# A change to a kernel

A Trainium2 kernel in raw Bass. Each change is traced through the code before it is run; then its result is given, and at the end why.

## The inputs

From the reference program:

~~~python
D_MODEL = 1024
BATCH = 1
SEQ = 256
DEPTH = 1
DEC_BATCH = 1
DEC_SEQ = 1024
PAST_LEN = 512
GRID_W = 64
HEAD_DIM = 128
N_HEADS = D_MODEL // HEAD_DIM
N_KV_HEADS = N_HEADS // 4
Q_BLOCK = 128
ROPE_THETA = 10000.0
ATTN_W = N_HEADS * HEAD_DIM
KV_W = N_KV_HEADS * HEAD_DIM
POOL_WINDOWS = (2, 4, 8, 16)
POOL_GROUPS = len(POOL_WINDOWS)
POOL_W = D_MODEL // 2
POOL_GC = POOL_W // POOL_GROUPS
IN_W = ATTN_W + 2 * KV_W + POOL_W + 2 * D_MODEL
N_EXP_GROUPS = 4
EXP_PER_GROUP = 4
N_EXPERTS = N_EXP_GROUPS * EXP_PER_GROUP
TOP_K = 2
D_EXPERT = 256
EPS = 1e-6
kernel_name = "hybrid_diffusion_prefix_gqa_pool_hiermoe_step"
_drawn_inputs = setup_inputs
def setup_inputs(seed: int = 0) -> dict:
    key = jax.random.key(seed)
    ks = jax.random.split(key, 26)
    f32 = jnp.float32
    nrm = lambda k, shape, s: jax.random.normal(k, shape, f32) * s
    return {
        'x_prompt': nrm(ks[0], (BATCH, SEQ, D_MODEL), 1.0),
        'x_sample': nrm(ks[1], (DEC_BATCH, DEC_SEQ, D_MODEL), 1.0),
        'cache_k': nrm(ks[2], (DEC_BATCH, DEPTH, PAST_LEN, N_KV_HEADS, HEAD_DIM), 1.0),
        'cache_v': nrm(ks[3], (DEC_BATCH, DEPTH, PAST_LEN, N_KV_HEADS, HEAD_DIM), 1.0),
        'c': nrm(ks[4], (DEC_BATCH, D_MODEL), 1.0),
        'c_ctx': nrm(ks[5], (D_MODEL,), 1.0),
        'norm1_g': 1.0 + nrm(ks[6], (DEPTH, D_MODEL), 0.02),
        'norm2_g': 1.0 + nrm(ks[7], (DEPTH, D_MODEL), 0.02),
        'w_ada': nrm(ks[8], (DEPTH, D_MODEL, 6 * D_MODEL), 0.5 * D_MODEL ** -0.5),
        'b_ada': nrm(ks[9], (DEPTH, 6 * D_MODEL), 0.02),
        'w_in': nrm(ks[10], (DEPTH, D_MODEL, IN_W), D_MODEL ** -0.5),
        'q_norm_g': 1.0 + nrm(ks[11], (DEPTH, HEAD_DIM), 0.02),
        'k_norm_g': 1.0 + nrm(ks[12], (DEPTH, HEAD_DIM), 0.02),
        'w_pool': nrm(ks[13], (DEPTH, POOL_GROUPS, POOL_GC, POOL_GC), POOL_GC ** -0.5),
        'pool_scale': 1.0 + nrm(ks[14], (DEPTH, POOL_W), 0.02),
        'w_branch_a': nrm(ks[15], (DEPTH, ATTN_W, D_MODEL), ATTN_W ** -0.5),
        'w_branch_b': nrm(ks[16], (DEPTH, POOL_W, D_MODEL), POOL_W ** -0.5),
        'w_out': nrm(ks[17], (DEPTH, D_MODEL, D_MODEL), D_MODEL ** -0.5),
        'w_router_group': nrm(ks[18], (DEPTH, D_MODEL, N_EXP_GROUPS), D_MODEL ** -0.5),
        'w_router_expert': nrm(ks[19], (DEPTH, D_MODEL, N_EXPERTS), D_MODEL ** -0.5),
        'w_exp_gate': nrm(ks[20], (DEPTH, N_EXPERTS, D_MODEL, D_EXPERT), D_MODEL ** -0.5),
        'w_exp_up': nrm(ks[21], (DEPTH, N_EXPERTS, D_MODEL, D_EXPERT), D_MODEL ** -0.5),
        'w_exp_down': nrm(ks[22], (DEPTH, N_EXPERTS, D_EXPERT, D_MODEL), D_EXPERT ** -0.5),
        'final_norm_g': 1.0 + nrm(ks[23], (D_MODEL,), 0.02),
    }
def setup_inputs(seed=0):
    import zlib
    import numpy as np
    out = dict(_drawn_inputs(seed))
    spreads = {}
    factors = {'cache_k': 8.0,
     'cache_v': 8.0,
     'norm1_g': 2.887,
     'norm2_g': 5.567,
     'q_norm_g': 8.0,
     'k_norm_g': 3.092,
     'pool_scale': 8.0,
     'final_norm_g': 2.902}
    for name, (base, spread) in spreads.items():
        noise = np.random.default_rng([zlib.crc32(name.encode()), seed]).standard_normal(out[name].shape)
        drawn = base * np.exp(spread * noise) if base else spread * noise
        out[name] = __import__('jax').numpy.asarray(drawn.astype(out[name].dtype))
    for name, factor in factors.items():
        out[name] = (out[name] * factor).astype(out[name].dtype)
    return out
~~~

## The kernel

This version passes the check below. Parts that the changes do not touch are left out, as marked.

~~~python
from collections import namedtuple
from contextlib import ExitStack
import numpy as np
import concourse.bass as bass
from concourse import mybir
ALU = mybir.AluOpType
ACT = mybir.ActivationFunctionType
AX = mybir.AxisListType
F32 = mybir.dt.float32
F32R = mybir.dt.float32r
I32 = mybir.dt.int32
P = 128
D = 1024
CTX, LAT, PAST = 256, 1024, 512
TOK = CTX + LAT
TILES = TOK // P
CTX_TILES = CTX // P
KC = D // P
HEADS, KV, HD = 8, 2, 128
GRP = HEADS // KV
KEYS = TOK + PAST
KEY_TILES = KEYS // P
LAT_KEYS = LAT + PAST
EG, EPG, NE, FE = 4, 4, 16, 256
# ... lines 25 to 27 left out
PAIR = 2 * P
QUAD = 32
N_ADA = 6 * D // PAIR
GROUPS = [(0, 512), (512, 512), (1024, 256)]
# ... lines 32 to 35 left out
HALF = TILES // 2
# ... lines 37 to 43 left out
        self.eng, self.sem, self.n, self.extra = eng, sem, 0, 0
    def step(self, ins):
        ins.then_inc(self.sem, 1)
        self.n += 1
        self.eng.wait_ge(self.sem, self.extra + self.n)
    def enter(self, i, per):
        self.start, self.per, self.extra = self.n, per, i * per
# ... lines 51 to 53 left out
def build(nc, io, last_block=99):
    with ExitStack() as ctx:
        base = (nc.sbuf_base + 31) // 32 * 32
        def at(name, shape, dt, off):
            return nc.alloc_sbuf_tensor_at(name, shape, dt, offset=base + off)
        early = []
        passed = nc.alloc_semaphore("passed")
        def sem(name):
            early.append(nc.alloc_semaphore(name))
            return early[-1]
        KB = 1024
        RA, RHL, RKV, RW, RS, RC = 0, 40 * KB, 120 * KB, 176 * KB, 200 * KB, 205 * KB
        psum = ctx.enter_context(nc.psum_tensor("psum", [P, 4096], F32))
# ... lines 67 to 71 left out
        ident = small("ident", [P, P])
# ... lines 73 to 91 left out
        h_hi = at("h_hi", [P, KC, TOK], F32R, RHL)
        h_lo = at("h_lo", [P, KC, TOK], F32R, RHL + 40 * KB)
        xt = at("xt", [P, TILES, D], F32, RA)
        xnT = at("xnT", [P, KC, TOK], F32, RKV)
        ada = [at(f"ada{j}", [P, KC, PAIR], F32, RKV + (40 + 8 * j) * KB) for j in range(2)]
# ... lines 97 to 104 stand in the diff
        sq_junk = at("sq_junk", [P, D], F32, RHL)
# ... lines 106 to 112 left out
        qT = at("qT", [P, HEADS, TOK], F32, RA)
# ... lines 114 to 118 left out
        kT_hi = at("kT_hi", [P, KV, KEYS], F32R, RKV)
# ... lines 120 to 132 stand in the diff
        XP_PAIRS, GATE_PAIRS, Q_PAIRS = 2, 8, 4
        G0, Q0, K0, V0 = 2, 10, 14, 15
        N_PAIRS = 16
        def pass_wait(pool):
            pool.sem_inc(passed, 1)
        par_sets = (0, 1536)
        AUX = (3072, 3584)
# ... lines 140 to 149 stand in the diff
                sp.dma_start(cc[:], io["cvec"]).then_inc(s["c_in"], 16)
# ... lines 151 to 204 left out
                load_w(V0)
# ... lines 206 to 220 stand in the diff
            @block.tensor
            def _(pe):
# ... lines 223 to 324 left out
                def sums(n, j):
                    pe.wait_ge(s[f"sq_r{j}"], n + 1)
                    for t in range(TILES):
                        a = par_sets[j] + TOK + t
                        mm = pe.matmul(psum[:, a:a + 96], sq[j][:, t * P:(t + 1) * P], ones[:, 0:96], start=True, stop=True)
                    mm.then_inc(s["ss_mm"], 1)
                def spread(n, j):
                    pe.wait_ge(s["rt_r"], 2 * n + j + 1)
                    pe.wait_ge(s["rs_out"], 2 * (2 * n + j))
                    for t in range(TILES):
                        a = par_sets[j] + TOK + t * P if t < CTX_TILES else AUX[0] + (t - CTX_TILES) * P
                        mm = pe.transpose(psum[:, a:a + P], rt[:, t:t + 1].broadcast_to([P, P]), ident[:])
                    mm.then_inc(s["rs_mm"], 1)
                def hooks(n, j):
                    return {2: lambda: sums(n, j), 5: lambda: spread(n, j)}
                with pe.Fori(0, Q_PAIRS) as i:
# ... lines 341 to 360 stand in the diff
                    act.wait_ge(s["xT_ps"], t + 1)
# ... lines 362 to 380 left out
                def split(n, j):
                    act.wait_ge(s["w_in0"], 16 * (n + 1))
                    act.wait_ge(s[f"mm{j}"], n)
                    nc.scalar.copy(w_hi[j][:], w_raw[:, :, j * P:(j + 1) * P]).then_inc(s[f"w_hi{j}"], 1)
# ... lines 385 to 442 left out
                    root(4, j)
# ... lines 444 to 461 stand in the diff
            def _(pool):
                def split(n, j):
                    pool.wait_ge(s[f"w_hi{j}"], n + 1)
                    nc.gpsimd.tensor_tensor(w_lo[j][:], w_raw[:, :, j * P:(j + 1) * P], w_hi[j][:], ALU.subtract).then_inc(s[f"w_lo{j}"], 1)
# ... lines 466 to 479 left out
                for j in range(2):
# ... lines 481 to 489 stand in the diff
            def _(dve):
# ... lines 491 to 638 left out
                with dve.Fori(0, Q_PAIRS) as i:
                    own.enter(i, 24)
                    for j in range(2):
# ... lines 642 to 644 left out
                        dve.sem_inc(s["q_fin"], 1)
                    own.leave(Q_PAIRS)
# ... lines 647 to 673 stand in the diff
        H_LO_POOL = (3, 7)
# ... lines 675 to 680 left out
        SCALE = HD ** -0.5
# ... lines 682 to 687 stand in the diff
            qt = u - 8 * kv
# ... lines 689 to 696 stand in the diff
            return 4 * x.u + g
        def banks_scored(x, g):
# ... lines 699 to 706 stand in the diff
                    after(x, g)
                    if g < GRP - 1:
                        head(x, g + 1)
                if n is not None:
# ... lines 711 to 726 stand in the diff
                        own.enter(i, per)
# ... lines 728 to 730 left out
                    if own:
# ... lines 732 to 748 stand in the diff
                sp.wait_ge(s["a_fill"], 16 * (TILES + 2))
            @block.tensor
            def _(pe):
                def head(x, g):
# ... lines 753 to 771 left out
                def block_(x, g):
# ... lines 773 to 783 left out
                def tail(x):
                    for c in range(x.keys // P)[-3:]:
# ... lines 786 to 793 stand in the diff
                        pe.matmul(o, sq_hi[:, g, :], kT_lo[:, x.kv, 0:CTX], start=False, stop=False)
                        mm = pe.matmul(o, sq_lo[:, g, :], kT_hi[:, x.kv, 0:CTX], start=False, stop=True)
# ... lines 796 to 803 stand in the diff
                        mm.then_inc(s["c_turned"], 1)
                def short_value(z):
                    x = short[z]
                    pe.wait_ge(s["c_pv_out"], z)
                    for c, copied in enumerate(("c_out_a", "c_out_d")):
# ... lines 809 to 815 stand in the diff
                    act.wait_ge(s["a_neg_max"], 4 * x.u + g + 1)
                    if g == 0 and (not isinstance(x.u, int) or x.u > 1):
                        for b in range(3):
                            act.wait_ge(s[f"a_turned{b}"], 4 * x.u - 4)
                    nc.scalar.activation(prob[x.par][:, g, 0:x.keys], psum[:, SC:SC + x.keys], ACT.Exp, bias=nmax[:, x.par, g:g + 1],
                                         scale=SCALE, accum_out=esum[:, x.par, g:g + 1]).then_inc(s["a_exped"], 1)
                def block_(x, g):
# ... lines 823 to 827 left out
                def tail(x):
# ... lines 829 to 831 left out
                def short_score(z):
# ... lines 833 to 837 left out
                def short_turn(z):
                    act.wait_ge(s["c_turned"], 2 * z + 1)
                    nc.scalar.copy(sprobT[0][:], psum[:, TC[0]:TC[0] + 512]).then_inc(s["c_out_a"], 1)
                def short_value(z):
                    x = short[z]
# ... lines 843 to 849 stand in the diff
                    if not isinstance(x.u, int) or x.u > 1:
# ... lines 851 to 856 left out
                    nc.gpsimd.tensor_tensor(q_lo[x.par][:], q, q_hi[x.par][:], ALU.subtract).then_inc(s["a_q_lo_r"], 1)
                def head(x, g):
# ... lines 859 to 878 stand in the diff
                def head(x, g):
                    for b in range(3):
                        dve.wait_ge(s["a_scored"], banks_scored(x, g) + b + 1)
                        ins = nc.vector.reduce_max(rmax[:, b:b + 1], psum[:, SC + 512 * b:SC + 512 * (b + 1)], AX.X)
                    own.step(ins)
                    own.step(nc.vector.reduce_max(rmax[:, 3:4], rmax[:, 0:3], AX.X))
                    nc.vector.tensor_scalar(nmax[:, x.par, g:g + 1], rmax[:, 3:4], -SCALE, None, ALU.mult).then_inc(s["a_neg_max"], 1)
                def block_(x, g):
# ... lines 887 to 889 left out
                def after(x, g):
# ... lines 891 to 894 left out
                def short_score(z):
# ... lines 896 to 899 left out
                def short_norm(z):
                    dve.wait_ge(s["c_exped"], GRP * (z + 1))
                    dve.wait_ge(s["c_normed"], z)
                    own.step(nc.vector.reciprocal(short_inv[:], short_sum[:]))
                    nc.vector.tensor_tensor(sprob[:], sprob[:], short_inv[:].unsqueeze(2).broadcast_to([P, GRP, CTX]), ALU.mult).then_inc(s["c_normed"], 1)
# ... lines 905 to 911 stand in the diff
            @block.sync
# ... lines 913 to 939 stand in the diff
                    else:
# ... lines 941 to 945 left out
            def _(pe):
                def product(o, w_h, w_l, j, a_hi, a_lo, k0, k1, sem_, ready=None, hooks={}):
# ... lines 948 to 956 left out
                    mm.then_inc(sem_, 1)
# ... lines 958 to 973 stand in the diff
                    branches(i + 1, 0)
                    branches(i + 1, 1)
                def merged_ready(k):
# ... lines 977 to 987 left out
                def out(n, j, ready=None, hooks={}):
                    pe.wait_ge(s[f"m_wo_hi{j}"], n + 1)
# ... lines 990 to 998 stand in the diff
                    out(i + 1, 1, hooks={3: lambda: turn(i + 1, 0)})
                turn(3, 1)
            @block.scalar
# ... lines 1002 to 1015 stand in the diff
                def split_wo(n, j):
# ... lines 1017 to 1023 stand in the diff
                for k in range(KC):
                    act.wait_ge(s["m_merged"], k + 1)
                    nc.scalar.copy(h_hi[:, k, :], merged[:, k, :]).then_inc(s["m_mg_hi"], 1)
                def out(n, j, more=True):
                    act.wait_ge(s[f"m_mmO{j}"], n + 1)
                    for q, (g, w) in enumerate(STREAMS):
                        nc.scalar.mul(ost[j][:, g:g + w], psum[:, par_sets[j] + g:par_sets[j] + g + w],
                                      gate1[:, 2 * j + q:2 * j + q + 1]).then_inc(s[f"m_ost_r{j}"], 1)
                    if more:
                        split_wo(n + 1, j)
# ... lines 1034 to 1048 left out
            def _(pool):
                def split_wm(n, j):
                    pool.wait_ge(s[f"m_wm_hi{j}"], n + 1)
                    nc.gpsimd.tensor_tensor(wm_lo[j][:], wm_raw[:, :, j * P:(j + 1) * P], wm_hi[j][:], ALU.subtract).then_inc(s[f"m_wm_lo{j}"], 1)
# ... lines 1053 to 1059 stand in the diff
                def split_wo(n, j):
                    pool.wait_ge(s[f"m_wo_hi{j}"], n + 1)
                    nc.gpsimd.tensor_tensor(wo_lo[j][:], wo_raw[:, :, j * P:(j + 1) * P], wo_hi[j][:], ALU.subtract).then_inc(s[f"m_wo_lo{j}"], 1)
# ... lines 1063 to 1071 left out
            def _(dve):
                own = Tally(dve, s["m_dve_c"])
                for k in range(KC):
# ... lines 1075 to 1095 stand in the diff
                for k in range(KC):
                    if k not in H_LO_POOL:
                        dve.wait_ge(s["m_mg_hi"], k + 1)
                        nc.vector.tensor_tensor(h_lo[:, k, :], merged[:, k, :], h_hi[:, k, :], ALU.subtract).then_inc(s["m_mg_lo_d"], 1)
                dve.wait_ge(s["m_x_in"], 16)
                with dve.Fori(0, 4) as i:
                    for j in range(2):
                        for q, (g, w) in enumerate(GROUPS):
                            dve.wait_ge(s["m_o_turn"], 6 * i + 3 * j + q + 1)
                            bank = AUX[(3 * j + q) % 2]
                            v = x1[:, g // P:(g + w) // P, bass.ds((2 * i + j) * P, P)]
# ... lines 1107 to 1112 stand in the diff
        route = at("route", [P, ROUTE_W], F32, RHL + 72 * KB)
        r_at = [RKV + 48 * KB]
        def routed(name, shape, dt=F32):
# ... lines 1116 to 1134 left out
        sums = routed("sums", [P, NE, NE])
# ... lines 1136 to 1287 left out
                nc.gpsimd.tensor_copy(before_r[:], tabs["before"]).then_inc(s["r_tabs"], 1)
# ... lines 1289 to 1812 left out
def kernel(**inputs):
# ... lines 1814 to 1817 left out
    arrays = layouts({name: _np.asarray(a) for name, a in inputs.items()})
# ... lines 1819 to 1829 stand in the diff
~~~

## The check

Each version is built for the chip and then run in the instruction-level simulator with its race detector on. The run must end, and the outputs must be finite and agree with the reference within bounds. A version can fail by a data race, a semaphore race, a deadlock, NaN or inf, wrong values, a read of memory that it has not written, or a refusal by the build. The simulator fills memory that was never written with NaN and refuses most reads of bytes that still belong to an earlier tile. The race detector takes semaphore waits and drains, with what follows from them, as order. Queue order serves between TensorE's matmuls and transposes, except in the row-tile case below; on another engine it does not order a compute instruction's write after an earlier compute instruction's read, whatever the distance. It also counts as data races, when nothing orders them, two engines on one PSUM bank and 32-partition quadrant, reads included; two matmuls from different row tiles of one tiling mode into one bank and quadrant; and two Pool instructions in which different Q7 cores both read or both write the same 16 partitions, the cores being counted from each operand's start partition. A wait on an engine's compute instruction covers its earlier compute instructions. Most reads of SBUF or PSUM bytes last written under another tensor's name are refused, padding included.

## Change 1, to the kernel above

~~~diff
--- before.py
+++ after.py
@@ -97,8 +97,9 @@
         ada_raw = [at(f"ada_raw{j}", [P, KC, PAIR], F32, RHL + o * KB) for j, o in enumerate((20, 60, 30, 70))]
         ada_first_buf = ada + ada_raw + ada
         w_raw = at("w_raw", [P, KC, PAIR], F32, RW)
-        w_hi = [at(f"w_hi{j}", [P, KC, P], F32R, RW + (8 + 8 * j) * KB) for j in range(2)]
-        w_lo = [at(f"w_lo{j}", [P, KC, P], F32R, RW + (12 + 8 * j) * KB) for j in range(2)]
+        v_hi = at("v_hi", [P, 2, KC, P], F32R, RW + 8 * KB)
+        v_lo = at("v_lo", [P, 2, KC, P], F32R, RW + 16 * KB)
+        w_hi, w_lo = ([v[:, j] for j in range(2)] for v in (v_hi, v_lo))
         stage = at("stage", [P, TOK], F32, RS)
         cs32 = at("cs32", [P, KC, QUAD], F32, RS)
         sel = at("sel", [P, QUAD], F32, RS + KB)
@@ -120,13 +121,14 @@
         kT_lo = at("kT_lo", [P, KV, KEYS], F32R, RKV + 14 * KB)
         vals = at("vals", [P, KEY_TILES, KV * HD], F32, RKV + 28 * KB)
         kraw = [stage, at("kraw1", [P, TOK], F32, RKV + 40 * KB)]
-        vraw = [stage, at("vraw1", [P, TOK], F32, RHL)]
+        sq_hi = at("sq_hi", [P, GRP, P], F32R, RW)
+        sq_lo = at("sq_lo", [P, GRP, P], F32R, RW + 2 * KB)
         kc_raw = at("kc_raw", [P, KV, PAST], F32, RHL + 8 * KB)
         s = {}
         for n in ("eps_r x_ss rs_used consts rope wpool_in icnt_in x_sq x_scaled xT_ps xT_outa xT_outd c_in c_sig c_silu fa_mm fa_rows fa_turn fa_mods ada_mm0 ada_mm1 ada_rows0 ada_rows1 ada_turn mods_r0 mods_r1 ada_in0 ada_in1 "
                   "mods_b h_raw h_hi_r h_lo_r w_in0 w_hi0 w_hi1 w_lo0 w_lo1 mm0 mm1 ps_free0 ps_free1 pad0 xp_in xp_used "
                   "d_done gate_r0 gate_r1 gate_st0 gate_st1 py_ps py_out py_st sq_r0 sq_r1 ss_mm rt_sq rt_r rs_mm rs_out q_raw q_sin q_cos q_fin "
-                  "k_fin k_hi k_lo kout v_raw vout v_ps v_out_a v_out_d cache_in cache_hi cache_lo dve_c").split():
+                  "k_fin k_hi k_lo kout vout v_mm v_out_a v_out_d cache_in cache_hi cache_lo sq_first dve_c").split():
             s[n] = sem("b1_" + n)
         x_in = [sem(f"x_in{t}") for t in range(TILES)]
         ada_first = [sem(f"ada_first{b}") for b in range(8)]
@@ -140,10 +142,8 @@
         ROWS_AT = AUX[0]
         FIRST = (0, 4, 1, 5, 2, 6, 3, 7)
         X_BUFS = 4
-        def v_chunk(n):
-            j, (g, w) = n // 3, GROUPS[n % 3]
-            return (vals[:, g // P:(g + w) // P, j * HD:(j + 1) * HD],
-                    psum[:, AUX[n % 2]:AUX[n % 2] + w].rearrange("p (t d) -> p t d", d=P))
+        def v_pair(p):
+            return vals[:, 2 * p:2 * p + 2, :].rearrange("p t n -> p (t n)"), psum[:, 512 * p:512 * (p + 1)]
         with nc.Block() as block:
             @block.sync
             def _(sp):
@@ -206,15 +206,14 @@
                 for j in range(2):
                     sp.wait_ge(s["q_raw"], HEADS + j + 1)
                     sp.dma_start(io["out_k"][j], kraw[j][:, 0:CTX]).then_inc(s["kout"], 16)
-                for j in range(2):
-                    sp.wait_ge(s["v_raw"], j + 1)
-                    if j == 1:
-                        sp.dma_start(kc_raw[:], io["cache_k"]).then_inc(s["cache_in"], 16)
-                        sp.wait_ge(s["k_fin"], 2)
-                        sp.dma_start(vals[:, TILES:KEY_TILES, :], io["cache_v"]).then_inc(s["cache_in"], 16)
-                    sp.dma_start(io["out_v"][j], vraw[j][:, 0:CTX]).then_inc(s["vout"], 16)
                 sp.wait_ge(s["kout"], 32)
-                sp.wait_ge(s["vout"], 32)
+                sp.wait_ge(s["k_lo"], 2)
+                sp.dma_start(vals[:, TILES:KEY_TILES, :], io["cache_v"]).then_inc(s["cache_in"], 16)
+                sp.wait_ge(s["v_out_a"], 1)
+                sp.dma_start(io["out_v"].rearrange("(t p) n -> p t n", p=P), vals[:, 0:CTX_TILES, :]).then_inc(s["vout"], 16)
+                sp.wait_ge(s["v_mm"], TILES)
+                sp.dma_start(kc_raw[:], io["cache_k"]).then_inc(s["cache_in"], 16)
+                sp.wait_ge(s["vout"], 16)
                 for j in range(2):
                     sp.wait_ge(s[f"gate_st{j}"], 16 * GATE_PAIRS)
                 sp.wait_ge(s["cache_in"], 32)
@@ -341,20 +340,26 @@
                     project(i + Q0, 1, hooks=hooks(i, 0))
                     project(i + Q0 + 1, 0, hooks=hooks(i, 1))
                 project(K0, 1, hooks=hooks(4, 0))
-                project(V0, 0, hooks=hooks(4, 1))
-                project(V0, 1)
+                def v_tile(t):
+                    o = psum[:, t * KV * HD:(t + 1) * KV * HD]
+                    h = slice(t * P, (t + 1) * P)
+                    for k in range(KC):
+                        pe.matmul(o, h_hi[:, k, h], v_hi[:, :, k, :], start=(k == 0), stop=False)
+                        pe.matmul(o, h_hi[:, k, h], v_lo[:, :, k, :], start=False, stop=False)
+                        mm = pe.matmul(o, h_lo[:, k, h], v_hi[:, :, k, :], start=False, stop=(k == KC - 1))
+                    mm.then_inc(s["v_mm"], 1)
                 for j in range(2):
-                    pe.wait_ge(s["v_raw"], j + 1)
-                    for q, (g, w) in enumerate(GROUPS):
-                        n = 3 * j + q
-                        if n == 0:
-                            pe.wait_ge(s["rs_out"], 20)
-                        if n >= 2:
-                            pe.wait_ge(s["v_out_d" if n % 2 else "v_out_a"], n // 2)
-                        for r in range(w // P):
-                            mm = pe.transpose(psum[:, AUX[n % 2] + r * P:AUX[n % 2] + (r + 1) * P],
-                                              vraw[j][:, g + r * P:g + (r + 1) * P], ident[:])
-                        mm.then_inc(s["v_ps"], 1)
+                    pe.wait_ge(s[f"w_hi{j}"], V0 + 1)
+                    pe.wait_ge(s[f"w_lo{j}"], V0 + 1)
+                pe.wait_ge(s["ps_free0"], V0)
+                for t in range(TILES):
+                    if t == 6:
+                        pe.wait_ge(s["ps_free1"], V0)
+                    v_tile(t)
+                    if t == 1:
+                        sums(4, 1)
+                    if t == 3:
+                        spread(4, 1)
             @block.scalar
             def _(act):
                 def act_out(t):
@@ -444,18 +449,11 @@
                 for j in range(2):
                     act.wait_ge(s["k_fin"], j + 1)
                     nc.scalar.copy(kT_hi[:, j, 0:TOK], kraw[j][:]).then_inc(s["k_hi"], 1)
-                act.wait_ge(s["k_lo"], 2)
-                act.wait_ge(s["kout"], 32)
-                for j in range(2):
-                    act.wait_ge(s[f"mm{j}"], V0 + 1)
-                    if j == 1:
-                        act.wait_ge(s["mm1"], V0 + 1)
-                    nc.scalar.copy(vraw[j][:], psum[:, par_sets[j]:par_sets[j] + TOK]).then_inc(s["v_raw"], 1)
                 act.wait_ge(s["q_fin"], HEADS)
                 act.wait_ge(s["k_fin"], 2)
-                for n in range(0, 6, 2):
-                    act.wait_ge(s["v_ps"], n + 1)
-                    nc.scalar.copy(*v_chunk(n)).then_inc(s["v_out_a"], 1)
+                for p in range(0, HALF, 2):
+                    act.wait_ge(s["v_mm"], 2 * p + 2)
+                    nc.scalar.copy(*v_pair(p)).then_inc(s["v_out_a"], 1)
                 act.wait_ge(s["cache_in"], 32)
                 nc.scalar.copy(kT_hi[:, :, TOK:KEYS], kc_raw[:]).then_inc(s["cache_hi"], 1)
             @block.gpsimd
@@ -481,9 +479,14 @@
                     split(V0, j)
                     pool.wait_ge(s["q_sin"], HEADS + j + 1)
                     nc.gpsimd.tensor_tensor(kraw[j][:, CTX:TOK], kraw[j][:, CTX:TOK], cos[:], ALU.mult).then_inc(s["q_cos"], 1)
+                pool.wait_ge(s["q_fin"], HEADS)
                 for j in range(2):
                     pool.wait_ge(s["k_hi"], j + 1)
                     nc.gpsimd.tensor_tensor(kT_lo[:, j, 0:TOK], kraw[j][:], kT_hi[:, j, 0:TOK], ALU.subtract).then_inc(s["k_lo"], 1)
+                pool.wait_ge(s["w_lo1"], N_PAIRS)
+                nc.gpsimd.tensor_copy(sq_hi[:], qT[:, 0:GRP, 0:P]).then_inc(s["sq_first"], 1)
+                pool.wait_ge(s["sq_first"], 1)
+                nc.gpsimd.tensor_tensor(sq_lo[:], qT[:, 0:GRP, 0:P], sq_hi[:], ALU.subtract).then_inc(s["sq_first"], 1)
                 pool.wait_ge(s["cache_hi"], 1)
                 nc.gpsimd.tensor_tensor(kT_lo[:, :, TOK:KEYS], kc_raw[:], kT_hi[:, :, TOK:KEYS], ALU.subtract).then_inc(s["cache_lo"], 1)
             @block.vector
@@ -647,27 +650,33 @@
                 for j in range(2):
                     norm_rope(4, j, kraw[j][:], lambda a, b: kraw[j][a:b, CTX:TOK])
                     dve.sem_inc(s["k_fin"], 1)
-                for n in range(1, 6, 2):
-                    dve.wait_ge(s["v_ps"], n + 1)
-                    nc.vector.tensor_copy(*v_chunk(n)).then_inc(s["v_out_d"], 1)
+                dve.wait_ge(s["k_lo"], 2)
+                for p in range(1, HALF, 2):
+                    dve.wait_ge(s["v_mm"], 2 * p + 2)
+                    nc.vector.tensor_copy(*v_pair(p)).then_inc(s["v_out_d"], 1)
         if last_block == 1:
             return dict(vals=vals, qT=qT, kT_hi=kT_hi, kT_lo=kT_lo, mods=mods)
         nc.clear_and_free_semaphores(early)
         nc.all_engine_barrier()
-        pool_hi = at("pool_hi", [P, 4, TOK], F32R, RKV)
-        pool_lo = at("pool_lo", [P, 4, TOK], F32R, RKV + 20 * KB)
-        pool_raw = at("pool_raw", [P, 4, TOK], F32, RKV + 20 * KB)
-        KM = KC + 4
-        wm_hi = [at(f"wm_hi{j}", [P, KM, P], F32R, RKV + (42 + 12 * j) * KB) for j in range(2)]
-        wm_lo = [at(f"wm_lo{j}", [P, KM, P], F32R, RKV + (48 + 12 * j) * KB) for j in range(2)]
-        wm_raw = at("wm_raw", [P, KM, PAIR], F32, RW + 12 * KB)
+        early.clear()
+        POOL_AT = (44, 49, 54, 68)
+        pool_hi = [at(f"pool_hi{k}", [P, TOK], F32R, RHL + (24 + 5 * k) * KB) for k in range(4)]
+        pool_lo = [at(f"pool_lo{k}", [P, TOK], F32R, RHL + POOL_AT[k] * KB) for k in range(4)]
+        pool_raw = [at(f"pool_raw{k}", [P, TOK], F32, RHL + POOL_AT[k] * KB) for k in range(4)]
+        wb_raw = [at(f"wb_raw{b}", [P, 4, P], F32, RW + (12 + 2 * b) * KB) for b in range(3)]
+        wb_lo = [at(f"wb_lo{b}", [P, 4, P], F32R, RW + (12 + 2 * b) * KB) for b in range(3)]
+        wb_hi = [at(f"wb_hi{b}", [P, 4, P], F32R, RW + (18 + 2 * b) * KB) for b in range(3)]
+        gbuf = [stage, at("gbuf1", [P, TOK], F32, RHL + 73 * KB)]
+        wm_raw = at("wm_raw", [P, KC, PAIR], F32, RW)
+        wm_hi = [at(f"wm_hi{j}", [P, KC, P], F32R, RW + (8 + 4 * j) * KB) for j in range(2)]
+        wm_lo = [at(f"wm_lo{j}", [P, KC, P], F32R, RW + (16 + 4 * j) * KB) for j in range(2)]
         merged = at("merged", [P, KC, TOK], F32, RA)
-        wo_raw = at("wo_raw", [P, KC, PAIR], F32, RW + 12 * KB)
-        wo_hi = [at(f"wo_hi{j}", [P, KC, P], F32R, RKV + (42 + 8 * j) * KB) for j in range(2)]
-        wo_lo = [at("wo_lo0", [P, KC, P], F32R, RKV + 46 * KB), at("wo_lo1", [P, KC, P], F32R, RW + 20 * KB)]
-        ost = [stage, at("ost1", [P, TOK], F32, RKV)]
+        wo_raw = at("wo_raw", [P, KC, PAIR], F32, RKV)
+        wo_hi = [at(f"wo_hi{j}", [P, KC, P], F32R, RKV + (8 + 4 * j) * KB) for j in range(2)]
+        wo_lo = [at(f"wo_lo{j}", [P, KC, P], F32R, RKV + (16 + 4 * j) * KB) for j in range(2)]
+        ost = [stage, at("ost1", [P, TOK], F32, RKV + 24 * KB)]
         x1 = at("x1", [P, TILES, D], F32, RA)
-        for n in ("wm_in wm_hi0 wm_hi1 wm_lo0 wm_lo1 at_hi at_lo_d at_lo_p pl_in pl_hi pl_lo ga_in0 ga_in1 gb_in mmA mmB a_out b_out merged "
+        for n in ("wm_in wm_hi0 wm_hi1 wm_lo0 wm_lo1 at_hi at_lo_d at_lo_p ga_in bg_in0 bg_in1 mmA a_out merged "
                   "mg_hi mg_lo_d mg_lo_p wo_in wo_hi0 wo_hi1 wo_lo0 wo_lo1 mmO0 mmO1 ost_r0 ost_r1 o_turn o_add "
                   "x_in dve_c act_c").split():
             s["m_" + n] = sem("b3_" + n)
@@ -682,6 +691,8 @@
         for n in ("q_hi_r q_lo_r scored neg_max exped normed turned0 turned1 turned2 t_out0 t_out1 t_out2 "
                   "pv0 pv1 pv2 pv_unit pv_out dve_c fill zero").split():
             s["a_" + n] = sem("b2_" + n)
+        for n in "pl_in pl_hi pl_lo w_in0 w_in1 w_in2 w_hi w_lo gb_in0 gb_in1 mm out st0 st1".split():
+            s["g_" + n] = sem("b2_pool_" + n)
         for n in "q_hi q_lo scored neg_max exped normed turned out_a out_d pv pv_out".split():
             s["c_" + n] = sem("b2_short_" + n)
         def latent(u, kv):
@@ -689,8 +700,6 @@
             return Unit(u, kv, (qt + CTX_TILES) * P, None, LAT_KEYS, CTX)
         units = [latent(u, u // 8)._replace(par=u % 2) for u in range(16)]
         short = [Unit(z, z // 2, z % 2 * P, 0, CTX, 0) for z in range(4)]
-        sq_hi = at("sq_hi", [P, GRP, P], F32R, RW)
-        sq_lo = at("sq_lo", [P, GRP, P], F32R, RW + 2 * KB)
         sprob = at("sprob", [P, GRP, CTX], F32, RW + 4 * KB)
         sprobT = [at(f"sprobT{c}", [P, GRP * P], F32, RW + (8 + 2 * c) * KB) for c in range(2)]
         def uses(x, g):
@@ -699,8 +708,9 @@
             return 12 * x.u + 3 * g
         def chunks(x, g):
             return range(3 * g, 3 * g + 3)
+        FILLS = [((), ()), ((), range(0, 4)), (range(4, 7), range(7, 11)), (range(11, 14), range(14, 18)), (range(18, 21), range(21, 24))]
         def over_units(eng, head, block_, after, tail, own=None, per=0, short_score=lambda z: None, short_norm=lambda z: None,
-                       short_turn=lambda z: None, short_value=lambda z: None):
+                       short_turn=lambda z: None, short_value=lambda z: None, fill=lambda f: None, ready=lambda: None, merge_weights=lambda: None, settled=lambda: None):
             def step(w, x, n):
                 for g in range(GRP):
                     block_(w, g)
@@ -711,16 +721,26 @@
                     head(n, 0)
                 tail(w)
             for g in range(GRP + 1):
-                head(units[g // GRP], g % GRP)
+                if g < GRP:
+                    head(units[0], g)
                 if g:
                     short_turn(g - 1)
+                for f in FILLS[g][0]:
+                    fill(f)
+                if g:
+                    short_value(g - 1)
                 if g < GRP:
                     short_score(g)
                     after(units[0], g)
-                if g:
-                    short_value(g - 1)
-                if g < GRP:
                     short_norm(g)
+                else:
+                    pass
+                if g == 0:
+                    ready()
+                for f in FILLS[g][1]:
+                    fill(f)
+            head(units[1], 0)
+            settled()
             for kv in range(KV):
                 with eng.Fori(0, 3) as i:
                     if own:
@@ -732,17 +752,41 @@
                         own.leave(3)
                 for u in ((7, 8) if kv == 0 else (15,)):
                     step(units[u - 1], units[u], units[u + 1] if u < 15 else None)
+                if kv == 0:
+                    merge_weights()
             for g in range(GRP):
                 block_(units[15], g)
             tail(units[15])
-        SS, TC, SV = 1536, (2560, 3072), 3584
+        SS, TC, SV = 1536, (1536, 2048), 2560
+        FILL_PS = (3072, 3584)
         def turned_out(eng, copy, x, g, b, m):
             eng.wait_ge(s[f"a_turned{b}"], m + 1)
             copy(probT[b][g % 2][:], psum[:, TP + 512 * b:TP + 512 * b + 512]).then_inc(s[f"a_t_out{b}"], 1)
         with nc.Block() as block:
             @block.sync
             def _(sp):
-                sp.dma_start(wm_raw[:], io["w_merge"][0]).then_inc(s["m_wm_in"], 16)
+                for k in range(4):
+                    sp.dma_start(pool_raw[k][:], io["poolT"][k]).then_inc(s["g_pl_in"], 16)
+                def load_wb(c):
+                    sp.dma_start(wb_raw[c % 3][:], io["w_merge"][c // 2, :, KC:KC + 4, c % 2 * P:(c % 2 + 1) * P]).then_inc(s[f"g_w_in{c % 3}"], 16)
+                def load_gb(c):
+                    sp.dma_start(gbuf[c % 2][:], io["gates"][KC + c]).then_inc(s[f"g_gb_in{c % 2}"], 16)
+                for c in range(3):
+                    load_wb(c)
+                for c in range(2):
+                    load_gb(c)
+                for c in range(KC):
+                    sp.wait_ge(s["g_out"], 3 * (c + 1))
+                    sp.dma_start(io["gates"][KC + c], gbuf[c % 2][:]).then_inc(s[f"g_st{c % 2}"], 16)
+                    if c + 3 < KC:
+                        load_wb(c + 3)
+                    if c + 2 < KC:
+                        sp.wait_ge(s[f"g_st{c % 2}"], 16 * (c // 2 + 1))
+                        load_gb(c + 2)
+                for j in range(2):
+                    sp.wait_ge(s[f"g_st{j}"], 16 * KC // 2)
+                sp.wait_ge(s["c_turned"], 8)
+                sp.dma_start(wm_raw[:], io["w_merge"][0, :, 0:KC, :]).then_inc(s["m_wm_in"], 16)
                 sp.wait_ge(s["a_zero"], 1)
                 for t in range(TILES + 2):
                     sp.dma_start(io["y_sum"][t * P:(t + 1) * P, :], stage[:, 0:D]).then_inc(s["a_fill"], 16)
@@ -786,8 +830,10 @@
                         values(x, c)
                 def short_score(z):
                     x = short[z]
-                    pe.wait_ge(s["c_q_lo"], z + 1)
-                    pe.wait_ge(s["c_exped"], GRP * z)
+                    if z:
+                        pe.wait_ge(s["c_q_lo"], z)
+                        pe.wait_ge(s["c_out_a"], z)
+                        pe.wait_ge(s["c_out_d"], z)
                     for g in range(GRP):
                         o = psum[:, SS + CTX * g:SS + CTX * (g + 1)]
                         pe.matmul(o, sq_hi[:, g, :], kT_hi[:, x.kv, 0:CTX], start=True, stop=False)
@@ -796,8 +842,6 @@
                     mm.then_inc(s["c_scored"], 1)
                 def short_turn(z):
                     pe.wait_ge(s["c_normed"], z + 1)
-                    pe.wait_ge(s["c_out_a"], z)
-                    pe.wait_ge(s["c_out_d"], z)
                     for c in range(2):
                         for h in range(GRP):
                             mm = pe.transpose(psum[:, TC[c] + h * P:TC[c] + (h + 1) * P], sprob[:, h, c * P:(c + 1) * P], ident[:])
@@ -809,7 +853,28 @@
                         pe.wait_ge(s[copied], z + 1)
                         mm = pe.matmul(psum[:, SV:SV + 512], vals[:, c, x.kv * HD:(x.kv + 1) * HD], sprobT[c][:], start=(c == 0), stop=(c == 1))
                     mm.then_inc(s["c_pv"], 1)
-                over_units(pe, head, block_, lambda x, g: None, tail, short_score=short_score, short_turn=short_turn, short_value=short_value)
+                def fill(f):
+                    c, (g, w) = f // 3, GROUPS[f % 3]
+                    if f == 0:
+                        pe.wait_ge(s["g_pl_hi"], 4)
+                        pe.wait_ge(s["g_pl_lo"], 4)
+                    if f % 3 == 0:
+                        pe.wait_ge(s["g_w_hi"], c + 1)
+                        pe.wait_ge(s["g_w_lo"], c + 1)
+                    if f >= 2:
+                        pe.wait_ge(s["g_out"], f - 1)
+                    for k in range(4):
+                        for w_, b in ((wb_hi, pool_hi), (wb_hi, pool_lo), (wb_lo, pool_hi)):
+                            mm = pe.matmul(psum[:, FILL_PS[f % 2]:FILL_PS[f % 2] + w], w_[c % 3][:, k, :], b[k][:, g:g + w],
+                                           start=(k == 0 and b is pool_hi and w_ is wb_hi), stop=(k == 3 and w_ is wb_lo))
+                    mm.then_inc(s["g_mm"], 1)
+                def settled():
+                    pe.wait_ge(s["c_out_a"], 4)
+                    pe.wait_ge(s["c_out_d"], 4)
+                    pe.wait_ge(s["c_pv_out"], 4)
+                    pe.wait_ge(s["g_out"], 3 * KC)
+                over_units(pe, head, block_, lambda x, g: None, tail, short_score=short_score, short_turn=short_turn, short_value=short_value,
+                           fill=fill, settled=settled)
             @block.scalar
             def _(act):
                 def head(x, g):
@@ -843,7 +908,26 @@
                     act.wait_ge(s["c_pv"], z + 1)
                     nc.scalar.copy(qT[:, x.kv * GRP:(x.kv + 1) * GRP, x.tok:x.tok + P],
                                    psum[:, SV:SV + 512].rearrange("p (h n) -> p h n", n=P)).then_inc(s["c_pv_out"], 1)
-                over_units(act, head, block_, lambda x, g: None, tail, short_score=short_score, short_turn=short_turn, short_value=short_value)
+                def split_wb(c):
+                    act.wait_ge(s[f"g_w_in{c % 3}"], 16 * (c // 3 + 1))
+                    if c >= 3:
+                        act.wait_ge(s["g_mm"], 3 * (c - 2))
+                    nc.scalar.copy(wb_hi[c % 3][:], wb_raw[c % 3][:]).then_inc(s["g_w_hi"], 1)
+                def ready():
+                    act.wait_ge(s["g_pl_in"], 64)
+                    for k in range(4):
+                        nc.scalar.copy(pool_hi[k][:], pool_raw[k][:]).then_inc(s["g_pl_hi"], 1)
+                    for c in range(2):
+                        split_wb(c)
+                def fill(f):
+                    if f % 3 == 0 and f // 3 + 2 < KC:
+                        split_wb(f // 3 + 2)
+                def merge_weights():
+                    act.wait_ge(s["m_wm_in"], 16)
+                    for j in range(2):
+                        nc.scalar.copy(wm_hi[j][:], wm_raw[:, :, j * P:(j + 1) * P]).then_inc(s[f"m_wm_hi{j}"], 1)
+                over_units(act, head, block_, lambda x, g: None, tail, short_score=short_score, short_turn=short_turn, short_value=short_value,
+                           fill=fill, ready=ready, merge_weights=merge_weights)
             @block.gpsimd
             def _(pool):
                 def split(x):
@@ -859,20 +943,18 @@
                     if g == 0:
                         split(x)
                 def short_score(z):
+                    if z == 0:
+                        return
                     x = short[z]
                     pool.wait_ge(s["c_scored"], z)
                     q = qT[:, x.kv * GRP:(x.kv + 1) * GRP, x.tok:x.tok + P]
                     nc.gpsimd.tensor_copy(sq_hi[:], q).then_inc(s["c_q_hi"], 1)
-                    pool.wait_ge(s["c_q_hi"], z + 1)
+                    pool.wait_ge(s["c_q_hi"], z)
                     nc.gpsimd.tensor_tensor(sq_lo[:], q, sq_hi[:], ALU.subtract).then_inc(s["c_q_lo"], 1)
-                def short_value(z):
-                    if z == len(short) - 1:
-                        pool.wait_ge(s["m_wm_in"], 16)
-                        nc.gpsimd.tensor_copy(wm_hi[0][:], wm_raw[:, :, 0:P]).then_inc(s["m_wm_hi0"], 1)
-                        pool.wait_ge(s["m_wm_hi0"], 1)
-                        nc.gpsimd.tensor_tensor(wm_lo[0][:], wm_raw[:, :, 0:P], wm_hi[0][:], ALU.subtract).then_inc(s["m_wm_lo0"], 1)
-                nc.gpsimd.memset(stage[:, 0:D], 0.0).then_inc(s["a_zero"], 1)
-                over_units(pool, head, lambda x, g: None, lambda x, g: None, lambda x: None, short_score=short_score, short_value=short_value)
+                def merge_weights():
+                    pool.wait_ge(s["g_st0"], 16 * KC // 2)
+                    nc.gpsimd.memset(stage[:, 0:D], 0.0).then_inc(s["a_zero"], 1)
+                over_units(pool, head, lambda x, g: None, lambda x, g: None, lambda x: None, short_score=short_score, merge_weights=merge_weights)
             @block.vector
             def _(dve):
                 own = Tally(dve, s["a_dve_c"])
@@ -905,7 +987,29 @@
                 def short_turn(z):
                     dve.wait_ge(s["c_turned"], 2 * z + 2)
                     nc.vector.tensor_copy(sprobT[1][:], psum[:, TC[1]:TC[1] + 512]).then_inc(s["c_out_d"], 1)
-                over_units(dve, head, block_, after, lambda x: None, own, 24, short_score, short_norm, short_turn)
+                def low_wb(c):
+                    dve.wait_ge(s["g_w_hi"], c + 1)
+                    nc.vector.tensor_tensor(wb_lo[c % 3][:], wb_raw[c % 3][:], wb_hi[c % 3][:], ALU.subtract).then_inc(s["g_w_lo"], 1)
+                def ready():
+                    for k in range(4):
+                        dve.wait_ge(s["g_pl_hi"], k + 1)
+                        nc.vector.tensor_tensor(pool_lo[k][:], pool_raw[k][:], pool_hi[k][:], ALU.subtract).then_inc(s["g_pl_lo"], 1)
+                    for c in range(2):
+                        low_wb(c)
+                def fill(f):
+                    c, (g, w) = f // 3, GROUPS[f % 3]
+                    if f % 3 == 0:
+                        dve.wait_ge(s[f"g_gb_in{c % 2}"], 16 * (c // 2 + 1))
+                    dve.wait_ge(s["g_mm"], f + 1)
+                    v = gbuf[c % 2][:, g:g + w]
+                    nc.vector.tensor_tensor(v, v, psum[:, FILL_PS[f % 2]:FILL_PS[f % 2] + w], ALU.mult).then_inc(s["g_out"], 1)
+                    if f % 3 == 0 and c + 2 < KC:
+                        low_wb(c + 2)
+                def merge_weights():
+                    for j in range(2):
+                        dve.wait_ge(s[f"m_wm_hi{j}"], 1)
+                        nc.vector.tensor_tensor(wm_lo[j][:], wm_raw[:, :, j * P:(j + 1) * P], wm_hi[j][:], ALU.subtract).then_inc(s[f"m_wm_lo{j}"], 1)
+                over_units(dve, head, block_, after, lambda x: None, own, 24, short_score, short_norm, short_turn, fill=fill, ready=ready, merge_weights=merge_weights)
         if last_block == 2:
             return dict(qT=qT)
         with nc.Block() as block:
@@ -913,27 +1017,30 @@
             def _(sp):
                 def load_wm(n):
                     sp.wait_ge(s["m_wm_lo1"], n)
-                    sp.dma_start(wm_raw[:], io["w_merge"][bass.ds(n, 1)].rearrange("o p k n -> p (o k) n")).then_inc(s["m_wm_in"], 16)
+                    sp.dma_start(wm_raw[:], io["w_merge"][bass.ds(n, 1), :, 0:KC, :].rearrange("o p k n -> p (o k) n")).then_inc(s["m_wm_in"], 16)
                 def load_wo(n):
                     sp.wait_ge(s["m_wo_lo1"], n)
                     sp.dma_start(wo_raw[:], io["w_out"][bass.ds(n, 1)].rearrange("o p k n -> p (o k) n")).then_inc(s["m_wo_in"], 16)
-                sp.dma_start(pool_raw[:], io["poolT"].rearrange("c p n -> p c n")).then_inc(s["m_pl_in"], 16)
+                load_wo(0)
+                sp.dma_start(stage[:], io["gates"][0]).then_inc(s["m_ga_in"], 16)
                 sp.wait_ge(s["m_at_hi"], KC)
                 sp.wait_ge(s["m_at_lo_d"], KC - len(H_LO_POOL))
                 sp.wait_ge(s["m_at_lo_p"], len(H_LO_POOL))
-                def load_gates(n, j):
+                def load_bg(n, j):
                     sp.dma_start(merged[:, bass.ds(2 * n + j, 1), :].rearrange("p o n -> p (o n)"),
-                                 io["gates"][bass.ds(2 * n + j, 1)].rearrange("o p n -> p (o n)")).then_inc(s[f"m_ga_in{j}"], 16)
-                    sp.wait_ge(s["m_merged"], 2 * n + j)
-                    sp.dma_start(stage[:], io["gates"][bass.ds(2 * n + j + KC, 1)].rearrange("o p n -> p (o n)")).then_inc(s["m_gb_in"], 16)
+                                 io["gates"][bass.ds(2 * n + j + KC, 1)].rearrange("o p n -> p (o n)")).then_inc(s[f"m_bg_in{j}"], 16)
+                def load_ga(m):
+                    sp.wait_ge(s["m_merged"], m)
+                    sp.dma_start(stage[:], io["gates"][bass.ds(m, 1)].rearrange("o p n -> p (o n)")).then_inc(s["m_ga_in"], 16)
                 with sp.Fori(0, 3) as i:
-                    load_gates(i, 0)
+                    load_bg(i, 0)
+                    load_bg(i, 1)
                     load_wm(i + 1)
-                    load_gates(i, 1)
-                load_gates(3, 0)
-                sp.wait_ge(s["m_wm_lo1"], 4)
-                load_wo(0)
-                load_gates(3, 1)
+                    load_ga(2 * i + 1)
+                    load_ga(2 * i + 2)
+                load_bg(3, 0)
+                load_bg(3, 1)
+                load_ga(KC - 1)
                 for k in range(KC):
                     if k in H_LO_POOL:
                         sp.wait_ge(s["m_mg_lo_p"], H_LO_POOL.index(k) + 1)
@@ -958,16 +1065,12 @@
                 def attn_ready(k):
                     pe.wait_ge(s["m_at_hi"], k + 1)
                     pe.wait_ge(s["m_at_lo_p"], H_LO_POOL.index(k) + 1) if k in H_LO_POOL else pe.wait_ge(s["m_at_lo_d"], lo_before[k] + 1)
-                def pool_ready(k):
-                    pe.wait_ge(s["m_pl_hi"], k + 1)
-                    pe.wait_ge(s["m_pl_lo"], k + 1)
                 def branches(n, j, first=False):
                     pe.wait_ge(s[f"m_wm_hi{j}"], n + 1)
                     pe.wait_ge(s[f"m_wm_lo{j}"], n + 1)
-                    pe.wait_ge(s["m_a_out"], 2 * n + j)
-                    product(par_sets[0], wm_hi, wm_lo, j, h_hi, h_lo, 0, KC, s["m_mmA"], attn_ready if first else None)
-                    pe.wait_ge(s["m_b_out"], 2 * n + j)
-                    product(par_sets[1], wm_hi, wm_lo, j, pool_hi, pool_lo, KC, KM, s["m_mmB"], pool_ready if first else None)
+                    if not isinstance(n, int) or n:
+                        pe.wait_ge(s["m_a_out"], 2 * n + j - 1)
+                    product(par_sets[j], wm_hi, wm_lo, j, h_hi, h_lo, 0, KC, s["m_mmA"], attn_ready if first else None)
                 branches(0, 0, True)
                 branches(0, 1)
                 with pe.Fori(0, 3) as i:
@@ -990,9 +1093,9 @@
                     pe.wait_ge(s[f"m_wo_lo{j}"], n + 1)
                     pe.wait_ge(s[f"m_ost_r{j}"], 2 * n)
                     product(par_sets[j], wo_hi, wo_lo, j, h_hi, h_lo, 0, KC, s[f"m_mmO{j}"], ready, hooks)
+                pe.wait_ge(s["m_a_out"], KC - 1)
+                out(0, 0, merged_ready)
                 pe.wait_ge(s["m_a_out"], KC)
-                out(0, 0, merged_ready)
-                pe.wait_ge(s["m_b_out"], KC)
                 out(0, 1, hooks={3: lambda: turn(0, 0)})
                 with pe.Fori(0, 3) as i:
                     out(i + 1, 0, hooks={3: lambda: turn(i, 1)})
@@ -1002,14 +1105,10 @@
             def _(act):
                 def split_wm(n, j):
                     act.wait_ge(s["m_wm_in"], 16 * (n + 1))
-                    act.wait_ge(s["m_mmB"], 2 * n - 1 + j) if not isinstance(n, int) or n else None
+                    act.wait_ge(s["m_mmA"], 2 * n - 1 + j)
                     nc.scalar.copy(wm_hi[j][:], wm_raw[:, :, j * P:(j + 1) * P]).then_inc(s[f"m_wm_hi{j}"], 1)
                 for k in range(KC):
                     nc.scalar.copy(h_hi[:, k, :], qT[:, k, :]).then_inc(s["m_at_hi"], 1)
-                act.wait_ge(s["m_pl_in"], 16)
-                for k in range(4):
-                    nc.scalar.copy(pool_hi[:, k, :], pool_raw[:, k, :]).then_inc(s["m_pl_hi"], 1)
-                split_wm(0, 1)
                 with act.Fori(0, 3) as i:
                     split_wm(i + 1, 0)
                     split_wm(i + 1, 1)
@@ -1017,7 +1116,6 @@
                     act.wait_ge(s["m_wo_in"], 16 * (n + 1))
                     act.wait_ge(s[f"m_mmO{j}"], n)
                     nc.scalar.copy(wo_hi[j][:], wo_raw[:, :, j * P:(j + 1) * P]).then_inc(s[f"m_wo_hi{j}"], 1)
-                act.wait_ge(s["m_mmB"], KC - 1)
                 split_wo(0, 0)
                 split_wo(0, 1)
                 act.wait_ge(s["m_mmA"], KC)
@@ -1053,7 +1151,6 @@
                 for k in H_LO_POOL:
                     pool.wait_ge(s["m_at_hi"], k + 1)
                     nc.gpsimd.tensor_tensor(h_lo[:, k, :], qT[:, k, :], h_hi[:, k, :], ALU.subtract).then_inc(s["m_at_lo_p"], 1)
-                split_wm(0, 1)
                 with pool.Fori(0, 3) as i:
                     split_wm(i + 1, 0)
                     split_wm(i + 1, 1)
@@ -1075,21 +1172,15 @@
                     if k not in H_LO_POOL:
                         dve.wait_ge(s["m_at_hi"], k + 1)
                         nc.vector.tensor_tensor(h_lo[:, k, :], qT[:, k, :], h_hi[:, k, :], ALU.subtract).then_inc(s["m_at_lo_d"], 1)
-                for k in range(4):
-                    dve.wait_ge(s["m_pl_hi"], k + 1)
-                    nc.vector.tensor_tensor(pool_lo[:, k, :], pool_raw[:, k, :], pool_hi[:, k, :], ALU.subtract).then_inc(s["m_pl_lo"], 1)
                 with dve.Fori(0, 4) as i:
-                    own.enter(i, 6)
+                    own.enter(i, 4)
                     for j in range(2):
                         v = merged[:, bass.ds(2 * i + j, 1), :].rearrange("p o n -> p (o n)")
-                        dve.wait_ge(s[f"m_ga_in{j}"], 16 * (i + 1))
+                        dve.wait_ge(s["m_ga_in"], 32 * i + 16 * (j + 1))
                         dve.wait_ge(s["m_mmA"], 2 * i + j + 1)
-                        own.step(nc.vector.tensor_tensor(v, v, psum[:, par_sets[0]:par_sets[0] + TOK], ALU.mult))
+                        own.step(nc.vector.tensor_tensor(stage[:], stage[:], psum[:, par_sets[j]:par_sets[j] + TOK], ALU.mult))
                         dve.sem_inc(s["m_a_out"], 1)
-                        dve.wait_ge(s["m_gb_in"], 32 * i + 16 * (j + 1))
-                        dve.wait_ge(s["m_mmB"], 2 * i + j + 1)
-                        own.step(nc.vector.tensor_tensor(stage[:], stage[:], psum[:, par_sets[1]:par_sets[1] + TOK], ALU.mult))
-                        dve.sem_inc(s["m_b_out"], 1)
+                        dve.wait_ge(s[f"m_bg_in{j}"], 16 * (i + 1))
                         own.step(nc.vector.tensor_tensor(v, v, stage[:], ALU.add))
                         dve.sem_inc(s["m_merged"], 1)
                     own.leave(4)
@@ -1107,6 +1198,8 @@
                             nc.vector.tensor_tensor(v, v, psum[:, bank:bank + w].rearrange("p (t n) -> p t n", n=P), ALU.add).then_inc(s["m_o_add"], 1)
         if last_block == 3:
             return dict(x1=x1)
+        nc.clear_and_free_semaphores(early)
+        nc.all_engine_barrier()
         h2 = at("h2", [P, TILES, D], F32, RHL)
         h2T = [at(f"h2T{j}", [P, KC, P], F32, RHL + (40 + 4 * j) * KB) for j in range(2)]
         rowb = at("rowb", [P, 6, D], F32, RHL + 48 * KB)
@@ -1819,11 +1912,11 @@
     nc = _bacc.Bacc("TRN2", target_bir_lowering=False, num_devices=1)
     f32 = _mybir.dt.float32
     io = {name: nc.dram_tensor("in_" + name, a.shape, f32, kind="ExternalInput").ap() for name, a in arrays.items()}
-    for name, shape in (("y", (TOK, D)), ("out_k", (KV, HD, CTX)), ("out_v", (KV, HD, CTX))):
+    for name, shape in (("y", (TOK, D)), ("out_k", (KV, HD, CTX)), ("out_v", (CTX, KV * HD))):
         io[name] = nc.dram_tensor(name, shape, f32, kind="ExternalOutput").ap()
     for name, shape in (("gates", (2 * KC, P, TOK)), ("poolT", (4, P, TOK)), ("h2d", (TOK, D)), ("y_sum", (TOK + 2 * P, D))):
         io[name] = nc.dram_tensor(name, shape, f32).ap()
     build(nc, io)
     r = _run(nc, [{"in_" + name: a for name, a in arrays.items()}], core_ids=[0]).results[0]
-    cache = [r[name].transpose(2, 0, 1).reshape(1, 1, CTX, KV, HD) for name in ("out_k", "out_v")]
+    cache = [r["out_k"].transpose(2, 0, 1).reshape(1, 1, CTX, KV, HD), r["out_v"].reshape(1, 1, CTX, KV, HD)]
     return r["y"][:CTX].reshape(1, CTX, D), r["y"][CTX:].reshape(1, LAT, D), cache[0], cache[1]
~~~

### Trace

1. Hunks in order.
 - w_hi/w_lo become slices of v_hi (RW+8K) and v_lo (RW+16K).
 - vraw goes; sq_hi and sq_lo are named at RW in block 1; semaphores v_mm and sq_first are added.
 - v_chunk becomes v_pair over banks 0 to 4. SP reorders the cache_k, cache_v and out_v DMAs.
 - PE computes V with tokens as output rows in `v_tile`. ACT and DVE copy pairs to vals; Pool makes the first sq_hi/sq_lo.
 - Block 3 buffers move. pool_hi, pool_lo, wb_* and gbuf are placed for block 2, with g_* semaphores.
 - Block 2 gets FILLS, `ready`, `settled`, `merge_weights` and new banks TC/SV/FILL_PS.
 - Block 3 drops the pool branch, alternates PSUM sets and loads combined gates. `early` is cleared and later freed again. out_v is (CTX, 256).

2. v_hi is 2·8·128·4 = 8 KiB, RW+8 to 16; v_lo is RW+16 to 24. `v_hi[:, :, k, :]` is 256 columns and `h_hi[:, k, h]` 128 stationary columns, so a tile writes 256 fp32 in bank t//2. Two tiles share a bank. The second one's start clears bits only after the first group ended, and the data stay, as the Trainium skill's PSUM page states.

3. Does `v_tile` overwrite live PSUM? `ps_free0` ≥ 15 frees set 0 from pair K0. spread(4,0) left data at 1280:1536, bank 2, which t=4 and 5 share. Between t=3 and t=4 stands spread(4,1), with `pe.wait_ge(s["rs_out"], 2 * (2 * n + j))` = 18, meaning spread index 8 is read out. Tiles 0 to 3 use banks 0 and 1. sums(4,1) and spread(4,1) use banks 5, 6 and 7; tiles 6 to 9 use banks 3 and 4 after ps_free1 ≥ 15. Closed by the 18.

4. Could PE wait on w_lo1 ≥ 16 while that waits on sums(4,1)? Pool's split(V0,1) follows q_sin ≥ 9, which needs only the K half 0, spread inside project(K0,1). On ACT, `root(4, j)` ends its loop and no split follows, so w_hi1 comes before root(4,1). No cycle shows. The lines before root are left out.

5. Copies: ACT p=0,2,4 at v_mm 2,6,10; DVE p=1,3 at 4,8. Each bank has finished before its reader. vals tiles 0 to 9 cover RKV+28 to 38K; kraw1 starts at 40K. cache_v covers 38 to 42K, over kraw1, and waits kout 32 and k_lo 2, the last readers. kc_raw at RHL+8 lies over h_hi and waits v_mm 10, so every h read is done. out_v waits v_out_a 1, which is pair 0, exactly the two context tiles. The (t p) n layout matches `reshape(1,1,CTX,KV,HD)`.

6. sq_hi overwrites w_raw. Pool waits w_lo1 ≥ 16; w_lo follows w_hi on both halves, so both readers are through. qT heads 0 to 3 are final by q_fin 8. sq_lo waits sq_first 1. PE reads both under these names in block 2, after the barrier.

7. Block 2 short units. SS occupies 1536:2560 and TC now the same banks. turn(z) waits c_normed z+1, which follows c_exped, so scores are dead. score(z) waits c_out_a z and c_out_d z, so the turned data are copied; it also waits c_q_lo z, and Pool skips z=0, giving count z. For z=1 Pool waits c_scored 1, then c_q_hi 1. For z=3 the counts are 3. SV in bank 5 waits c_pv_out z. sprobT rewrites follow c_turned, issued after the previous value matmul on PE.

8. Fills. Ranges 0-3, 4-6, 7-10, 11-13, 14-17, 18-20, 21-23 make 24 = 3·KC. f=0 waits all hi and lo planes, f=2 waits g_out 1, f=23 waits 22: the bank of f-2 is read. `start` holds only for k=0 with hi·hi. Each group is within 512 columns.

9. Is the wb ring safe? SP reloads slot 0 with c=3 after g_out 3, hence after PE's reads of wb_lo[0] at the same bytes. ACT's split_wb(3) waits g_w_in0 ≥ 32 and g_mm ≥ 3; DVE's low_wb(3) waits g_w_hi 4. In-place wb_lo and pool_lo are written after the hi copy has read raw. At f=3 ACT waits on SP, SP on g_out 3 from DVE's f=2, and PE f=3 needs only w_hi 2, w_lo 2 and g_out 2: no cycle. At f=6 the load needs g_out 6 from f=5. gbuf c=2 waits g_st0 16 before reloading; DVE waits g_gb_in0 32. The last split is c=7 at f=15.

10. Could attention buffers in RHL overwrite the pool operands? Their offsets are left out, though two prob buffers of 24 KiB make overlap with RHL+24 likely. The first prob[1] write is head(units[1],0), whose ACT waits a_neg_max 5; DVE issues that after fill(23), which waited g_mm 24, so PE's reads are covered. PE's turns and values follow `settled`, g_out 24, c_out 4 and c_pv_out 4. units[0] uses during the fills cannot be placed from the printed lines.

11. merge_weights. SP waits g_out 24, both g_st 64 and c_turned 8 before wm_raw over sq and sprob; the final transposes are done. ACT waits m_wm_in, so wm_hi over sprobT (c_pv 4 seen) and wb slots is ordered. DVE's wm_lo waits wm_hi. Pool zeroes stage after g_st0 64, all stores from gbuf[0]; SP's fills wait a_zero.

12. Block 3. PE (0,0),(0,1) use sets 0 and 1; (1,0) waits a_out 1, (1,1) 2, (3,1) 6. ACT's split n=1 waits mmA 1 and 2, n=3 waits 5 and 6: the slot's last product. load_wm(1) needs wm_lo1 1, already there. Gates: load_ga(m) waits m_merged m; DVE waits 16(m+1), from 16 to 128. bg_in reaches 64 each. DVE takes two steps per j, so `own.enter(i, 4)` fits. load_bg overwrites qT after all at_hi and at_lo counts. out(0,0) waits a_out 7 (set 0's last reader, m=6) and out(0,1) 8. wo_*, ost1 end at RKV+29K, disjoint; stage becomes ost[0] only after every merge. gates[KC+c] already holds gate times pool product, so the sum is the same.

13. `early.clear()` prevents freeing twice; the second clear uses the same block-end, clear, barrier form. DMA increments are awaited: pl_in 64, g_st, a_fill, ga_in, bg_in, x_in. No printed later line uses the freed names.

14. No printed line yields a fault. The riskiest new access is `v_tile(4)` in bank 2 beside the K scale readout, closed by rs_out ≥ 18 in spread(4,1); next is exp into prob[1], closed by g_mm 24 before a_neg_max 5. The residual doubt is the hidden RHL offsets. The forecast is a pass.

Verdict before the run: it passes the check (chance of passing: 81 in 100).

### Result

The version passed the check.

## Why change 1 passed

A near version failed with a data race:

~~~text
PsumBankConflict: PSUM bank conflict (core 0): PE WRITE(psum) and the earlier Activation READ(psum) both use PSUM bank 5, partitions 0-31, and nothing orders them: the earlier instruction is Activation instruction #188 and engine PE is only synchronized with Activation instructions through #187.
Prior Instruction I-4462 : ACT TensorCopy wait:S[b2_short_pv]>=4 out=[dt.float32@qT_100_set+5248:[[10240, 128], [1280, 4], [1, 128]]] in=[dt.float32@psum_set+2560:[[4096, 128], [1, 512]]]  update:S[b2_short_pv_out]++1
[cut]
~~~

From that version to this one:

~~~diff
--- before.py
+++ after.py
@@ -711,5 +711,5 @@
         FILLS = [((), ()), ((), range(0, 4)), (range(4, 7), range(7, 11)), (range(11, 14), range(14, 18)), (range(18, 21), range(21, 24))]
         def over_units(eng, head, block_, after, tail, own=None, per=0, short_score=lambda z: None, short_norm=lambda z: None,
-                       short_turn=lambda z: None, short_value=lambda z: None, fill=lambda f: None, ready=lambda: None, merge_weights=lambda: None):
+                       short_turn=lambda z: None, short_value=lambda z: None, fill=lambda f: None, ready=lambda: None, merge_weights=lambda: None, settled=lambda: None):
             def step(w, x, n):
                 for g in range(GRP):
@@ -741,4 +741,5 @@
                     fill(f)
             head(units[1], 0)
+            settled()
             for kv in range(KV):
                 with eng.Fori(0, 3) as i:
@@ -868,5 +869,11 @@
                                            start=(k == 0 and b is pool_hi and w_ is wb_hi), stop=(k == 3 and w_ is wb_lo))
                     mm.then_inc(s["g_mm"], 1)
-                over_units(pe, head, block_, lambda x, g: None, tail, short_score=short_score, short_turn=short_turn, short_value=short_value, fill=fill)
+                def settled():
+                    pe.wait_ge(s["c_out_a"], 4)
+                    pe.wait_ge(s["c_out_d"], 4)
+                    pe.wait_ge(s["c_pv_out"], 4)
+                    pe.wait_ge(s["g_out"], 3 * KC)
+                over_units(pe, head, block_, lambda x, g: None, tail, short_score=short_score, short_turn=short_turn, short_value=short_value,
+                           fill=fill, settled=settled)
             @block.scalar
             def _(act):
~~~

The place that could most easily have broken is the handover from the short units to the main loop. Short unit 3's values lie in `psum[:, SV:SV + 512]`. With `SV = 2560` that is bank 5, and ACT reads it in the `c_pv_out` copy.

`over_units` then issues `head(units[1], 0)` and goes on to unit 0's blocks. PE's waits there are left out of the print, but the message shows that none before the write in question covers that copy. Inside the short phase, `pe.wait_ge(s["c_pv_out"], z)` covers only the previous copy, so PE has seen at most 3.

`settled()` adds `pe.wait_ge(s["c_pv_out"], 4)`, and the neighbouring waits cover the turned copies and the fills' outputs. The near version lacked the parameter, the call and PE's function. Its run reports a PE write in bank 5 against Activation #188, the `b2_short_pv_out` copy from `psum_set+2560`, with PE synchronized only through #187. The PE instruction is cut. It is likely one of unit 0's transposes at `TP + 512 * b`; `TP`'s value is not printed.

The deciding rule is in the message and in the stated check: two engines on one bank and quadrant need order, reads included. The Trainium skill's PSUM page says such an overlap raises a hardware error on trn2. The near version on a chip: not run.

The trace in hindsight. Step 10 holds the deciding line: PE's turns and values follow `settled`, with `c_pv_out` 4. It offers this inside a question about RHL buffers and never names bank 5's reuse. Step 7 covers SV only between short units, and step 14 ranks `v_tile(4)` and `prob[1]` as riskiest, so the place where the near version failed is closed but not singled out. Steps 4 and 10 rest on left-out lines: those before `root`, and the RHL offsets with unit 0's buffer use. The pass settles both doubts for the simulator's check only.

To carry over. When a prologue's PSUM banks are handed to a main loop, check that the next writer waits for the last reader of each bank: a wait on count z inside the prologue leaves the final copy uncovered.
